# A change to a kernel

A Trainium2 kernel in raw Bass. Each change is traced through the code before it is run; then its result is given, and at the end why.

## The inputs

From the reference program:

~~~python
D_MODEL = 1024
BATCH = 1
SEQ = 512
DEPTH = 1
D_MIX = D_MODEL
MLSTM_WIDTH = D_MIX // 2
N_MLSTM_HEADS = 4
HEAD_DIM = MLSTM_WIDTH // N_MLSTM_HEADS
POOL_WIDTH = D_MIX - MLSTM_WIDTH
POOL_WINDOWS = (2, 4, 8, 16)
N_POOL_GROUPS = len(POOL_WINDOWS)
POOL_GROUP_DIM = POOL_WIDTH // N_POOL_GROUPS
CONV_WIDTH = 4
CHUNK = 64
D_FF = 2816
EPS = 1e-6
OFF_QK = 0
OFF_V = 2 * MLSTM_WIDTH
OFF_O = 3 * MLSTM_WIDTH
OFF_G = 4 * MLSTM_WIDTH
OFF_P = OFF_G + 2 * N_MLSTM_HEADS
D_IN_PROJ = OFF_P + POOL_WIDTH
kernel_name = "hymba_mlstm_pool_macaron"
_drawn_inputs = setup_inputs
def setup_inputs(seed: int = 0) -> dict:
    key = jax.random.key(seed)
    ks = jax.random.split(key, 24)
    nrm = lambda k, shape, scale: jax.random.normal(k, shape, jnp.float32) * scale
    gain = lambda k, shape: 1.0 + 0.1 * jax.random.normal(k, shape, jnp.float32)
    col_scale = jnp.ones((D_IN_PROJ,), jnp.float32).at[OFF_G:OFF_P].set(0.1)
    w_in = nrm(ks[5], (DEPTH, D_MODEL, D_IN_PROJ), D_MODEL ** -0.5) * col_scale
    b_i = nrm(ks[6], (DEPTH, N_MLSTM_HEADS), 0.1)
    b_f = jnp.linspace(3.0, 6.0, N_MLSTM_HEADS, dtype=jnp.float32)[None, :] + nrm(ks[7], (DEPTH, N_MLSTM_HEADS), 0.1)
    return {
        "x": nrm(ks[0], (BATCH, SEQ, D_MODEL), 1.0),
        "ffn1_norm": gain(ks[1], (DEPTH, D_MODEL)),
        "ffn1_w_gate": nrm(ks[2], (DEPTH, D_MODEL, D_FF), D_MODEL ** -0.5),
        "ffn1_w_up": nrm(ks[3], (DEPTH, D_MODEL, D_FF), D_MODEL ** -0.5),
        "ffn1_w_down": nrm(ks[4], (DEPTH, D_FF, D_MODEL), D_FF ** -0.5),
        "mix_norm": gain(ks[8], (DEPTH, D_MODEL)),
        "w_in": w_in,
        "b_gates": jnp.concatenate([b_i, b_f], axis=-1),
        "conv_w": nrm(ks[9], (DEPTH, CONV_WIDTH, 2 * MLSTM_WIDTH), CONV_WIDTH ** -0.5),
        "conv_b": nrm(ks[10], (DEPTH, 2 * MLSTM_WIDTH), 0.01),
        "mh_norm": gain(ks[11], (DEPTH, MLSTM_WIDTH)),
        "pool_w": nrm(ks[12], (DEPTH, N_POOL_GROUPS, POOL_GROUP_DIM, POOL_GROUP_DIM), POOL_GROUP_DIM ** -0.5),
        "pool_scale": gain(ks[13], (DEPTH, POOL_WIDTH)),
        "w_out": nrm(ks[14], (DEPTH, D_MIX, D_MODEL), D_MIX ** -0.5),
        "ffn2_norm": gain(ks[15], (DEPTH, D_MODEL)),
        "ffn2_w_gate": nrm(ks[16], (DEPTH, D_MODEL, D_FF), D_MODEL ** -0.5),
        "ffn2_w_up": nrm(ks[17], (DEPTH, D_MODEL, D_FF), D_MODEL ** -0.5),
        "ffn2_w_down": nrm(ks[18], (DEPTH, D_FF, D_MODEL), D_FF ** -0.5),
        "final_norm": gain(ks[19], (D_MODEL,)),
    }
def setup_inputs(seed=0):
    import zlib
    import numpy as np
    out = dict(_drawn_inputs(seed))
    spreads = {}
    factors = {'conv_b': 24.57}
    for name, (base, spread) in spreads.items():
        noise = np.random.default_rng([zlib.crc32(name.encode()), seed]).standard_normal(out[name].shape)
        drawn = base * np.exp(spread * noise) if base else spread * noise
        out[name] = __import__('jax').numpy.asarray(drawn.astype(out[name].dtype))
    for name, factor in factors.items():
        out[name] = (out[name] * factor).astype(out[name].dtype)
    return out
~~~

## The kernel

This version passes the check below. Parts that the changes do not touch are left out, as marked.

~~~python
from contextlib import ExitStack
import numpy as np
import concourse.bass as bass
from concourse import mybir
F32 = mybir.dt.float32
F32R = mybir.dt.float32r
I32 = mybir.dt.int32
ALU = mybir.AluOpType
ACT = mybir.ActivationFunctionType
P = 128
T = 512
D = 1024
KD = D // P
# ... lines 14 to 16 left out
TB = T // P
# ... lines 18 to 24 left out
UNIT = 8 * P
SLOTS = 4
RAWS = 2
DN_UNITS = 3
PLAIN = (4, 2)
NSP = (FB - PLAIN[0], FB - PLAIN[1])
SB = (0, NSP[0])
UPP1 = 0
DN1 = UPP1 + 2 * PLAIN[0]
MIX = DN1 + DN_UNITS * KD
QK_UNIT = [MIX + i for i in (1, 2, 3, 4, 6, 7, 9, 10)]
V_UNIT = [MIX + i for i in (5, 8, 11, 12)]
O_UNIT = MIX + 13
PL_UNIT = O_UNIT + HEADS
WO_UNIT = PL_UNIT + HEADS
UPP2 = WO_UNIT + KD
DN2 = UPP2 + 2 * PLAIN[1]
N_UNITS = DN2 + DN_UNITS * KD
SUP = (N_UNITS, N_UNITS + 2 * NSP[0])
AFTER = (DN1, DN2)
N_ROWS = N_UNITS + 2 * (NSP[0] + NSP[1])
PLAIN_BANKS = ((0, 1), (2, 3), (4, 5), (6, 1))
HALF = T // 2
KH = KD // 2
PLACE = {1: 0, 5: 1, 6: 2, 2: 3, 7: 4, 4: 5, 3: 7}
# ... lines 50 to 56 stand in the diff
MEAN_AT = (4, 5, 5, 3, 4)
V_GAIN = 0
V_CONVW = V_GAIN + 4 * KD
V_CONVB = V_CONVW + 4 * KD
V_MH = V_CONVB + KD
V_PSC = V_MH + HEADS
V_BG = V_PSC + HEADS
V_MEAN_D = V_BG + 1
V_MEAN_H = V_MEAN_D + 1
V_INV = V_MEAN_H + 1
N_VEC = V_INV + HEADS * MAXWIN
S_OFF = {0: 0, 1: 512, 3: 896, 2: 1024}
S_COLS = 1280
def build_layer(nc, weights, pool_w, x_t, vecs, consts, out):
    ctx = ExitStack()
    with ctx:
        def sb(name, shape, dt=F32):
            return ctx.enter_context(nc.sbuf_tensor(name, shape, dt))
        def sem(name):
            return ctx.enter_context(nc.semaphore(name))
        raw = sb("raw", [P, RAWS, UNIT])
        sums = sb("sums", [P, 4, T])
        w_hi = sb("w_hi", [P, SLOTS, UNIT], F32R)
        w_lo = sb("w_lo", [P, SLOTS, UNIT], F32R)
# ... lines 81 to 85 left out
        QK, VB, SC, PO, PW, NM, SEL = 0, 8, 12, 15, 17, 18, 19
        work = sb("work", [P, 5, T])
        rinv = sb("rinv", [P, T])
        vec = sb("vec", [P, N_VEC])
# ... lines 90 to 105 left out
        with ExitStack() as start_only:
            first4 = start_only.enter_context(nc.sbuf_tensor("first4", [P, KD, T], F32))
        arena = sb("arena", [P, 6, T])
        key_sum = sb("key_sum", [P, T])
        ps = ctx.enter_context(nc.psum_tensor("ps", [P, 8, T], F32))
# ... lines 111 to 120 left out
        ps_a = ps[:, 7, 0:HALF]
        ps_b = (ps[:, 4, 0:HALF], ps[:, 5, 0:HALF])
        ps_c = (ps[:, 6, 0:HALF], ps[:, 0, 0:HALF])
        XP = FB - KH
        sq, ssq = (work[:, 2], work[:, 3]), work[:, 4]
        zeros = sums[:, 0]
        probs = arena[:, 0:3].rearrange("p a n -> p (a n)")[:, 0:S_COLS]
        r_diag, t1, sqn = arena[:, 3], arena[:, 4], arena[:, 5]
        r_all = (work[:, 4], work[:, 3])
        gate_of = (work[:, 0], work[:, 1])
        pool_u = (work[:, 2], work[:, 0])
        pool_sums = ((work[:, 3], work[:, 4]), (arena[:, 0], arena[:, 1]))
        neg_m = (act_hi[0:HEADS, NM], act_lo[0:HEADS, NM])
        sel = act_hi[0:HEADS, SEL]
        p_hi = act_hi[:, SC:SC + 3].rearrange("p a n -> p (a n)")[:, 0:S_COLS]
        p_lo = act_lo[:, SC:SC + 3].rearrange("p a n -> p (a n)")[:, 0:S_COLS]
        ps_sc = ps[:, 2:5].rearrange("p a n -> p (a n)")[:, 0:S_COLS]
        ps_num, ps_col, ps_rep = ps[:, 5], ps[:, 6], ps[:, 7]
        qk_bank = (1, 4, 3)
        v_bank = (0, 7, 5, 6)
        r_bank = (2, 7, 7, 7)
        def proj_bank(i):
            return (1 + i) % 2
        raw_in = [sem(f"raw_in{i}") for i in range(RAWS)]
# ... lines 145 to 151 stand in the diff
        pool_sq = sem("pool_sq")
        sq_made, ssq_made, ssq_zero = sem("sq_made"), sem("ssq_made"), sem("ssq_zero")
        ms_made, rep_made, rinv_made = sem("ms_made"), sem("rep_made"), sem("rinv_made")
        col_step = sem("col_step")
        gate_scaled, silu_made = sem("gate_scaled"), sem("silu_made")
        prod_made, act_hi_made, act_made = sem("prod_made"), sem("act_hi_made"), sem("act_made")
        b1_made, t_step, t_hi_made, te_made, b11_made = sem("b1_made"), sem("t_step"), sem("t_hi_made"), sem("te_made"), sem("b11_made")
        blk_in = [sem(f"blk_in{i}") for i in range(4)]
        s_made = {i: sem(f"s{i}_made") for i in (1, 2, 3, 4)}
        f_hi = {i: sem(f"f_hi{i}") for i in PLACE}
        f_lo = {i: sem(f"f_lo{i}") for i in PLACE}
        p_done = {i: sem(f"p_done{i}") for i in PLACE}
        p1_copied, p5_copied, u2_copied = sem("p1_copied"), sem("p5_copied"), sem("u2_copied")
        c11_made, c12_made, c22_made = sem("c11_made"), sem("c12_made"), sem("c22_made")
        y_scaled = sem("y_scaled")
        u_made, conv0, conv_step, conv_done = sem("u_made"), sem("conv0"), sem("conv_step"), sem("conv_done")
        qk_silu, qk_hi_made, qk_made = sem("qk_silu"), sem("qk_hi_made"), sem("qk_made")
        g_dve, g_act, cm_made, cols_made = sem("g_dve"), sem("g_act"), sem("cm_made"), sem("cols_made")
        v_hi_made, v_made = sem("v_hi_made"), sem("v_made")
        o_scaled, o_made = sem("o_scaled"), sem("o_made")
        r_rep, r_copied, r_diag_made, e_made = sem("r_rep"), sem("r_copied"), sem("r_diag_made"), sem("e_made")
        sc_made, p_made, p_hi_made, p_split = sem("sc_made"), sem("p_made"), sem("p_hi_made"), sem("p_split")
        ks_step, ks_made = sem("ks_step"), sem("ks_made")
        num_made, sqn_made, t1_made, ms_h = sem("num_made"), sem("sqn_made"), sem("t1_made"), sem("ms_h")
        hcol_step, h_rep, hm_made = sem("hcol_step"), sem("h_rep"), sem("hm_made")
        mix_hi_made, mix_made = sem("mix_hi_made"), sem("mix_made")
        pu_made, win_step, pool_step, pool_done = sem("pu_made"), sem("win_step"), sem("pool_step"), sem("pool_done")
        pool_hi_made, pool_made, pm_made = sem("pool_hi_made"), sem("pool_made"), sem("pm_made")
        pw_hi_made, pw_made, pmx_hi, pmx_made = sem("pw_hi_made"), sem("pw_made"), sem("pmx_hi"), sem("pmx_made")
        zeros_made, y_made = sem("zeros_made"), sem("y_made")
        last_made, last_x, last_sq = sem("last_made"), sem("last_x"), sem("last_sq")
        gained, last_rinv, ya_made = sem("gained"), sem("last_rinv"), sem("ya_made")
        yb_made = sem("yb_made")
        block = ctx.enter_context(nc.Block())
        def scalar_of(col):
            return vec[:, col:col + 1]
        def f32(ap):
            return ap.bitcast(F32)
        def plain_x(k, part):
            spare, own = (act_hi, xg_hi) if part == 0 else (act_lo, xg_lo)
            return spare[:, XP + k] if k < KH else own[:, k]
        def factor(i, par, p):
            h = PLACE[i] + (par if i == 4 else 0)
            s = (AFTER[p] + h // 2) % SLOTS
            at = slice((h % 2) * T, (h % 2 + 1) * T)
            return w_hi[:, s, at], w_lo[:, s, at]
        def block_of(p, j):
# ... lines 199 to 204 stand in the diff
        def _(sp):
# ... lines 206 to 215 stand in the diff
                n = SUP[p] + 2 * s + j // 2
                at = slice((j % 2) * T, (j % 2 + 1) * T)
                sp.dma_start(block_of(p, j), weights[bass.ds(n, 1), :, at].rearrange("a p n -> p (a n)")
                             ).then_inc(blk_in[j], 16)
            def strassen_blocks(p):
                q = AFTER[p]
                sp.wait_ge(lo_made, q - 1)
                load_block(p, 0, 0)
                load_block(p, 0, 1)
                sp.wait_ge(lo_made, q)
                load_block(p, 0, 2)
                load_block(p, 0, 3)
                with sp.Fori(1, NSP[p]) as s:
                    sp.wait_ge(s_made[3], s + SB[p])
                    load_block(p, s, 2)
                    sp.wait_ge(f_lo[1], s + SB[p])
                    load_block(p, s, 0)
                    sp.wait_ge(f_lo[4], s + SB[p])
                    load_block(p, s, 3)
                    sp.wait_ge(f_lo[2], s + SB[p])
                    load_block(p, s, 1)
                sp.wait_ge(f_lo[1], SB[p] + NSP[p])
                sp.wait_ge(f_lo[2], SB[p] + NSP[p])
                load(q, q)
                sp.wait_ge(s_made[3], SB[p] + NSP[p])
                sp.wait_ge(f_lo[4], SB[p] + NSP[p])
                load(q + 1, q + 1)
            def units(first, end):
                loops = (end - first) // RAWS
                with sp.Fori(0, loops) as it:
                    for j in range(RAWS):
                        sp.wait_ge(lo_made, it * RAWS + (first + j - RAWS + 1))
                        load(it * RAWS + (first + j), first + j)
                for n in range(first + loops * RAWS, end):
                    sp.wait_ge(lo_made, n - RAWS + 1)
                    load(n, n)
            units(SLOTS + RAWS, DN1)
# ... lines 253 to 256 left out
            for a in range(2):
                at = slice(a * HALF, (a + 1) * HALF)
                for d, n in STORES:
                    if a == 1:
                        sp.wait_ge(y_made, d + n)
                    elif d < KH:
                        sp.wait_ge(yb_made, d + n)
                    else:
                        sp.wait_ge(ya_made, d + n - KH)
                    sp.dma_start(out[d * P:(d + n) * P, at].rearrange("(n p) t -> p n t", p=P),
                                 x[:, d:d + n, at]).then_inc(stored, 16)
            sp.wait_ge(stored, 2 * 16 * len(STORES))
        @block.tensor
        def _(pe):
            def three_passes(acc, hi, lo, m_hi, m_lo, first, last):
                pe.matmul(acc, hi, m_hi, start=first, stop=False)
                pe.matmul(acc, hi, m_lo, start=False, stop=False)
                return pe.matmul(acc, lo, m_hi, start=False, stop=last)
            def weight(n, tile):
                s = n % SLOTS
                return w_hi[:, s, tile * P:(tile + 1) * P], w_lo[:, s, tile * P:(tile + 1) * P]
            def column_block(n, seen, acc, before=None, m_hi=xg_hi, m_lo=xg_lo, plain=False, halves=False):
                if halves:
                    pe.wait_ge(early_lo, 1)
                else:
                    pe.wait_ge(lo_made, seen + 1)
                for k in range(KD):
                    if halves and k == KH:
                        pe.wait_ge(lo_made, seen + 1)
                    if before is not None:
                        before(k)
                    hi, lo = (plain_x(k, 0), plain_x(k, 1)) if plain else (m_hi[:, k], m_lo[:, k])
# ... lines 289 to 305 stand in the diff
                                   start=True, stop=True)
                return mm
            def mean_columns(stage):
                pe.wait_ge(ssq_made, KD * (stage + 1))
                for tb in range(TB):
                    mm = pe.matmul(ps_rep[:, tb:tb + 1], ssq[:, tb * P:(tb + 1) * P],
                                   scalar_of(V_MEAN_D), start=True, stop=True)
                mm.then_inc(ms_made, 1)
            def replicate(stage):
                pe.wait_ge(col_step, STEPS * (stage + 1))
                spread_columns(ps_rep, range(TB)).then_inc(rep_made, 1)
            def ffn_up(base, p, stage, mean_at, rep_at):
                def plain(f):
                    def before(unit):
                        def hook(k):
                            if unit == 0:
                                pe.wait_ge(xg_made, KD * stage + k + 1)
                            if (unit, k) == mean_at:
                                mean_columns(stage)
                            if (unit, k) == rep_at:
                                replicate(stage)
                        return hook
                    if f <= 1 and base == 0:
                        if f == 0:
                            first_units()
                        return
                    for i in range(2):
# ... lines 333 to 335 left out
                        column_block(n, n, ps[:, PLAIN_BANKS[f][i]], before(2 * f + i), plain=True, halves=n == SLOTS)
# ... lines 337 to 342 left out
                def product(i, s, par, acc, first=False):
                    pe.wait_ge(f_lo[i], s + (SB[p] + 1))
                    hi, lo = factor(i, par, p)
                    for k in range(KH):
                        at = slice(k * P, (k + 1) * P)
                        m_hi, m_lo = moving(i, k)
                        pe.matmul(acc, hi[:, at], m_hi, start=first and k == 0, stop=False, skip_group_check=True)
                        pe.matmul(acc, hi[:, at], m_lo, start=False, stop=False, skip_group_check=True)
                        mm = pe.matmul(acc, lo[:, at], m_hi, start=False, stop=k == KH - 1, skip_group_check=True)
                    mm.then_inc(p_done[i], 1)
# ... lines 353 to 392 left out
            def down_block(base, p, out_stage, d, j):
                acc = ps[:, 2 + j % 2]
                pe.wait_ge(ssq_made, d + (KD * (out_stage + 1) - 1))
                for f in range(FB):
# ... lines 397 to 401 left out
                    if f % KD == 0:
                        pe.wait_ge(lo_made, d * DN_UNITS + (base + f // KD + 1))
                    mm = three_passes(acc, *weight(n, f % KD), act_hi[:, f], act_lo[:, f],
                                      f == 0, f == FB - 1)
                    if f % KD == KD - 1 or f == FB - 1:
                        mm.then_inc(unit_used, 1)
# ... lines 408 to 411 left out
            def last_blocks():
                def mean_of_half(a):
                    for tb in range(2 * a, 2 * a + 2):
# ... lines 415 to 420 left out
                        mm = pe.matmul(ps_rep[:, tb:tb + 1], sq[1][:, at], scalar_of(V_MEAN_D), start=False, stop=True)
                    mm.then_inc(ms_made, 1)
                def spread_half(a):
                    pe.wait_ge(col_step, STEPS * (4 + a))
                    spread_columns(ps[:, 6], range(2 * a, 2 * a + 2)).then_inc(rep_made, 1)
# ... lines 426 to 429 left out
                for a in range(2):
                    at = slice(a * HALF, (a + 1) * HALF)
                    for f in range(FB):
                        n = base + f // KD
                        if a == 0 and f % KD == 0:
                            pe.wait_ge(lo_made, n + 1)
# ... lines 436 to 439 left out
                        mm = three_passes(ps[:, 3 + 2 * a, 0:HALF], *weight(n, f % KD), act_hi[:, f, at], act_lo[:, f, at],
                                          f == 0, f == FB - 1)
                    mm.then_inc(last_made, 1)
                mean_of_half(1)
                spread_half(1)
            def mixer():
                def spread(h):
                    bank = ps[:, r_bank[h]]
# ... lines 448 to 453 left out
                    for part in neg_m:
                        mm = pe.matmul(bank, sel[:, h * P:(h + 1) * P], part, start=part is neg_m[0],
                                       stop=part is neg_m[1])
                    mm.then_inc(r_rep, 1)
                def scores(h):
# ... lines 459 to 465 left out
                    for S in range(TB):
                        w = T - S * P
                        keys, queries = slice(S * P, (S + 1) * P), slice(S * P, T)
                        mm = three_passes(ps_sc[:, S_OFF[S]:S_OFF[S] + w],
# ... lines 470 to 472 left out
                    mm.then_inc(sc_made, 1)
                def values(h):
# ... lines 475 to 479 left out
                    for S in range(TB):
# ... lines 481 to 483 left out
                        three_passes(ps_num[:, S * P:T], act_hi[:, VB + S, v], act_lo[:, VB + S, v],
# ... lines 485 to 487 left out
                        mm = pe.matmul(ps_col[:, SUMW * S:SUMW * (S + 1)], key_sum[:, S * P:(S + 1) * P],
                                       ones[:, 0:SUMW], start=True, stop=True)
                    mm.then_inc(num_made, 1)
                def head_mean(h):
                    pe.wait_ge(sqn_made, h + 1)
                    pe.wait_ge(hcol_step, HSTEPS * h + 1)
                    for tb in range(TB):
                        mm = pe.matmul(ps_col[:, SUMW * TB + tb:SUMW * TB + tb + 1], sqn[:, tb * P:(tb + 1) * P],
                                       scalar_of(V_MEAN_H), start=True, stop=True)
                    mm.then_inc(ms_h, 1)
# ... lines 498 to 501 left out
                def proj(i, mean_of=None, rep_of=None):
# ... lines 503 to 517 left out
                    column_block(n, n, ps[:, proj_bank(i)], before)
                def pool_mix(i):
# ... lines 520 to 527 left out
                    three_passes(ps[:, 2 + i % 2], act_hi[:, PW, at], act_lo[:, PW, at],
                                 act_hi[:, PO + i % 2], act_lo[:, PO + i % 2], True, True).then_inc(pm_made, 1)
                pe.wait_ge(x_new, KD - 1)
                column_block(MIX, MIX, ps[:, 2], lambda k: pe.wait_ge(xg_made, KD + k + 1))
                mean_columns(1)
                for n in range(MIX + 1, O_UNIT):
                    if n in QK_UNIT:
# ... lines 535 to 537 left out
                        column_block(n, n, ps[:, qk_bank[i % 3]])
# ... lines 539 to 542 left out
                    pe.wait_ge(lo_made, n + 1)
                    for kk in range(2):
                        k = 2 * i + kk
                        wh = w_hi[:, n % SLOTS, kk * T:(kk + 1) * T]
                        wl = w_lo[:, n % SLOTS, kk * T:(kk + 1) * T]
                        for tb in range(TB):
                            xh = xg_hi[:, k, tb * P:(tb + 1) * P]
                            xl = xg_lo[:, k, tb * P:(tb + 1) * P]
                            mm = three_passes(ps[:, v_bank[tb]], xh, xl, wh, wl, k == 0, k == KD - 1)
                    mm.then_inc(unit_used, 1)
                    if i == 2:
                        pe.wait_ge(cm_made, 1)
                        pe.wait_ge(u_made, 6)
                        for what in range(2):
                            rows = arena[0:HEADS, 1 if what == 0 else 3]
                            for tb in range(TB):
                                at = 4 * (4 * what + tb)
                                mm = pe.transpose(ps[:, 3, at:at + 4], rows[:, tb * P:(tb + 1) * P],
                                                  ident[0:HEADS, 0:HEADS])
                        mm.then_inc(cols_made, 1)
# ... lines 563 to 581 left out
                def part(d, ks, first=False, last=False):
                    for k in ks:
                        if k >= HEADS:
                            pe.wait_ge(pmx_made, 2 * HEADS - k)
                        mm = three_passes(ps[:, 4 + d], *weight(WO_UNIT + d, k), act_hi[:, QK + k], act_lo[:, QK + k],
                                          first and k == ks[0], last and k == ks[-1])
                    if last:
                        mm.then_inc(unit_used, 1)
                pe.wait_ge(mix_made, HEADS)
                pe.wait_ge(lo_made, WO_UNIT + 1)
                part(0, (0, 1, 2, 3), first=True)
                pool_mix(2)
                part(0, (7, 6))
                pe.wait_ge(lo_made, WO_UNIT + 2)
                part(1, (0, 1, 2, 3, 7, 6), first=True)
                pool_mix(3)
                part(0, (5,))
                part(1, (5,))
                part(0, (4,), last=True)
                part(1, (4,), last=True)
                for d in range(2, KD):
                    n = WO_UNIT + d
                    if d >= 4:
                        pe.wait_ge(x_new, KD + d - 3)
                    column_block(n, n, ps[:, 4 + d % 4],
                                 m_hi=act_hi[:, QK:QK + KD], m_lo=act_lo[:, QK:QK + KD])
            pe.wait_ge(zeros_made, 1)
# ... lines 609 to 615 stand in the diff
            ffn_up(UPP2, 1, 2, (1, 2), (2, 0))
            ffn_down(DN2, 1, 2, KD // 4 - 1)
# ... lines 618 to 623 stand in the diff
                if not first:
                    act.wait_ge(unit_used, seen - (SLOTS - 1))
                act.activation(w_hi[:, k % SLOTS], raw[:, k % RAWS], ACT.Copy).then_inc(hi_made, 1)
            def prep_x(d, stage):
                if stage == 0:
                    act.wait_ge(x_in[d], 16)
                else:
                    act.wait_ge(x_new, KD * (stage - 1) + d + 1)
                if stage < 3:
                    hi = xg_hi[:, d] if stage == 1 else plain_x(d, 0)
                    act.activation(hi, x[:, d], ACT.Copy, scale=scalar_of(V_GAIN + stage * KD + d)
                                   ).then_inc(xhi_made, 1)
            def square_x(d, stage):
                n = KD * stage + d
                if n >= 2:
                    act.wait_ge(ssq_made, n - 1)
                act.activation(sq[n % 2], x[:, d], ACT.Square).then_inc(sq_made, 1)
            def terms_first(p, k):
                if k > 0:
                    act.wait_ge(t_step, 4 * (p * KH + k))
                act.activation(b1_sb, x[:, k], ACT.Copy, scale=scalar_of(V_GAIN + 2 * p * KD + k)).then_inc(b1_made, 1)
            def terms_hi(p, k):
                act.wait_ge(t_step, 4 * (p * KH + k) + 1)
                act.activation(xg_hi[:, k, HALF:T], tt[:, 0:HALF], ACT.Copy).then_inc(t_hi_made, 1)
                act.wait_ge(t_step, 4 * (p * KH + k) + 4)
                act.activation(xe_hi[:, :, k], tt[:, HALF:].rearrange("p (a n) -> p a n", n=HALF), ACT.Copy
                               ).then_inc(t_hi_made, 1)
            def own_block(p):
                act.wait_ge(xg_made, KD * 2 * p + KH)
                act.activation(xg_hi[:, 0:KH, 0:HALF], f32(act_hi[:, XP:FB, 0:HALF]), ACT.Copy).then_inc(b11_made, 1)
                act.activation(xg_lo[:, 0:KH, 0:HALF], f32(act_lo[:, XP:FB, 0:HALF]), ACT.Copy).then_inc(b11_made, 1)
            def ffn_up(base, p, stage):
                q = AFTER[p]
                def hi_of(i, s, par):
# ... lines 658 to 665 left out
                    act.activation(factor(i, par, p)[0], src, ACT.Copy).then_inc(f_hi[i], 1)
# ... lines 667 to 669 left out
                def act_high(f):
                    act.wait_ge(prod_made, f + (p * FB + 1))
                    hi = act_hi[:, bass.ds(f, 1)].rearrange("p a n -> p (a n)")
                    act.activation(hi, u_full, ACT.Copy).then_inc(act_hi_made, 1)
                def split_after(j):
# ... lines 675 to 680 left out
                    act.activation(w_hi[:, n % SLOTS], raw[:, n % RAWS], ACT.Copy).then_inc(hi_made, 1)
                def iteration(s, par, head=False, tail=False):
                    act.wait_ge(p_done[1], s + (SB[p] + 1))
                    act.activation(p1_sb[par], ps_b[par], ACT.Copy).then_inc(p1_copied, 1)
# ... lines 685 to 687 left out
                    act.activation(p5_sb[par], ps_c[par], ACT.Copy).then_inc(p5_copied, 1)
# ... lines 689 to 692 left out
                    if head:
                        act.wait_ge(unit_used, q - 1)
# ... lines 695 to 698 left out
                    act.activation(u2_sb[par], ps_b[par], ACT.Copy).then_inc(u2_copied, 1)
# ... lines 700 to 703 left out
                    if not tail:
                        if head:
                            act.wait_ge(unit_used, q)
# ... lines 707 to 718 left out
                if p == 0:
# ... lines 720 to 722 left out
                    act.activation(w_hi[:, 0, 0:T], raw[:, 0, 0:T], ACT.Copy).then_inc(early_hi, 1)
# ... lines 724 to 726 left out
                    act.wait_ge(unit_used, 1)
                    act.activation(w_hi[:, 0, T:], raw[:, 0, T:], ACT.Copy).then_inc(hi_made, 1)
# ... lines 729 to 741 left out
                    act.wait_ge(unit_used, q - 3)
# ... lines 743 to 745 left out
                else:
                    terms_hi(1, 3)
                    act.wait_ge(unit_used, q - 3)
# ... lines 749 to 751 left out
                act.wait_ge(unit_used, q - 2)
# ... lines 753 to 756 left out
                act.wait_ge(unit_used, q - 1)
# ... lines 758 to 772 left out
            def out_blocks(base, per, stage):
                for d in range(KD):
                    for i in range(per):
                        n = base + per * d + SLOTS + i
# ... lines 777 to 789 left out
                    if stage == 3:
                        act.wait_ge(sq_made, KD * stage + d - POOL_SQ + 1)
                        act.activation(x[:, d], x[:, d], ACT.Copy, scale=scalar_of(V_GAIN + 3 * KD + d)
                                       ).then_inc(gained, 1)
            def last_gains():
                for a in range(2):
                    at = slice(a * HALF, (a + 1) * HALF)
                    act.wait_ge(last_sq, a + 1)
                    act.activation(x[:, KD - 1, at], x[:, KD - 1, at], ACT.Copy,
                                   scale=scalar_of(V_GAIN + 4 * KD - 1)).then_inc(gained, 1)
            def mixer():
                nxt = [MIX + SLOTS]
# ... lines 802 to 808 left out
                act.activation(arena[fr, 1], arena[fr, 0], ACT.Abs, bias=vec[fr, V_BG:V_BG + 1]).then_inc(g_act, 1)
# ... lines 810 to 813 left out
                def finish_qk(i):
# ... lines 815 to 818 left out
                    act.activation(act_hi[:, QK + h + HEADS * is_k], work[:, 2 + i % 2], ACT.Copy,
                                   scale=K_SCALE if is_k else 1.0).then_inc(qk_hi_made, 1)
                def copy_r(h):
# ... lines 822 to 824 left out
                    act.activation(r_all[h % 2], ps[:, r_bank[h]], ACT.Copy).then_inc(r_copied, 1)
# ... lines 826 to 866 left out
                def probs_hi(h):
# ... lines 868 to 870 left out
                    act.activation(p_hi, probs, ACT.Copy).then_inc(p_hi_made, 1)
# ... lines 872 to 876 left out
                def mixed_hi(h):
                    act.wait_ge(hm_made, h + 1)
                    act.activation(act_hi[:, QK + h], t1, ACT.Copy).then_inc(mix_hi_made, 1)
                def pool_hi(i):
# ... lines 881 to 883 left out
                    act.activation(act_hi[:, PO + i % 2], pool_sums[i % 2][(HEADS - i) % 2], ACT.Copy).then_inc(pool_hi_made, 1)
                def pool_mixed_hi(i):
                    g = HEADS - 1 - i
                    act.wait_ge(pm_made, i + 1)
                    act.activation(act_hi[:, QK + HEADS + g], ps[:, 2 + i % 2], ACT.Copy,
                                   scale=scalar_of(V_PSC + g)).then_inc(pmx_hi, 1)
                weights_of(0)
                for tb in range(TB):
                    act.wait_ge(unit_used, V_UNIT[3] + 1)
                    act.activation(act_hi[:, VB + tb], ps[:, v_bank[tb]], ACT.Copy, scale=rcol[:, tb:tb + 1]
# ... lines 894 to 900 left out
                act.activation(act_hi[:, PW], arena[:, 4], ACT.Copy).then_inc(pw_hi_made, 1)
# ... lines 902 to 906 left out
                        probs_hi(h)
                        if h == 1:
                            split_next()
                    else:
                        square_num(0)
                    if 1 <= h < HEADS - 1:
                        weights_of(h + 1)
                    gate(h)
                    if h:
                        split_next()
                        mixed_hi(h - 1)
                        square_num(h)
                split_next()
                mixed_hi(HEADS - 1)
                split_next()
                pool_hi(0)
                split_next()
                pool_hi(1)
                pool_mixed_hi(0)
                pool_hi(2)
                split_next()
                pool_mixed_hi(1)
                pool_hi(3)
                pool_mixed_hi(2)
# ... lines 931 to 941 stand in the diff
            ffn_up(UPP1, 0, 0)
            out_blocks(DN1, DN_UNITS, 1)
            mixer()
            out_blocks(WO_UNIT, 1, 2)
            ffn_up(UPP2, 1, 2)
# ... lines 947 to 952 stand in the diff
                pool.wait_ge(x_in[d], 16)
                if d == 0:
                    pool.tensor_tensor(ssq, x[:, d], x[:, d], ALU.mult).then_inc(ssq_made, 1)
                    continue
                pool.tensor_tensor(sq[d % 2], x[:, d], x[:, d], ALU.mult).then_inc(pool_sq, 1)
                pool.wait_ge(pool_sq, d)
                pool.wait_ge(ssq_made, d)
                pool.tensor_tensor(ssq, ssq, sq[d % 2], ALU.add).then_inc(ssq_made, 1)
            pool.wait_ge(const_in, 16 * 3)
            pool.wait_ge(unit_used, DN1 + 1)
            pool.dma_start(arena[:, 4], pool_w).then_inc(pw_in, 16)
            for h in range(HEADS):
                pool.wait_ge(r_copied, h + 1)
                if h == 0:
                    pool.wait_ge(cols_made, 1)
                else:
                    pool.wait_ge(e_made, h)
                for S in range(TB):
                    at = slice(S * P, (S + 1) * P)
                    ins = pool.tensor_tensor(r_diag[:, at], r_all[h % 2][:, at], mask[:], ALU.add)
                ins.then_inc(r_diag_made, 1)
                pool.wait_ge(p_made, h + 1)
                if h >= 1:
                    pool.wait_ge(num_made, h)
# ... lines 977 to 1003 left out
        def _(dve):
            def split_lo(k, seen):
                dve.wait_ge(hi_made, seen + 1)
                dve.tensor_tensor(w_lo[:, k % SLOTS], raw[:, k % RAWS], f32(w_hi[:, k % SLOTS]),
                                  ALU.subtract).then_inc(lo_made, 1)
            def split_xg(d, stage):
                dve.wait_ge(xhi_made, KD * stage + d + 1)
                hi, lo = (xg_hi[:, d], xg_lo[:, d]) if stage == 1 else (plain_x(d, 0), plain_x(d, 1))
                dve.scalar_tensor_tensor(lo, x[:, d], scalar_of(V_GAIN + stage * KD + d),
                                         f32(hi), ALU.mult, ALU.subtract).then_inc(xg_made, 1)
# ... lines 1014 to 1076 left out
            def ffn_up(base, p, stage):
# ... lines 1078 to 1109 left out
                def plain_gate(f):
                    if f > 0:
                        dve.wait_ge(prod_made, p * FB + f)
                    dve.wait_ge(unit_used, base + 2 * f + 1)
                    dve.tensor_tensor(g_full, ps[:, PLAIN_BANKS[f][0]], rinv[:], ALU.mult).then_inc(gate_scaled, 1)
                def plain_product(f):
                    dve.wait_ge(silu_made, f + (p * FB + 1))
                    dve.wait_ge(unit_used, base + 2 * f + 2)
                    if f > 0:
                        dve.wait_ge(act_made, p * FB + f)
                    dve.tensor_tensor(u_full, ps[:, PLAIN_BANKS[f][1]], g_full, ALU.mult).then_inc(prod_made, 1)
# ... lines 1121 to 1172 left out
                if p == 0:
                    terms(0, 0)
                    dve.wait_ge(early_hi, 1)
                    dve.tensor_tensor(w_lo[:, 0, 0:T], raw[:, 0, 0:T], f32(w_hi[:, 0, 0:T]), ALU.subtract).then_inc(early_lo, 1)
                    inverse_rms(stage)
                    terms_lo(0, 0)
                    dve.wait_ge(hi_made, SLOTS + 1)
                    dve.tensor_tensor(w_lo[:, 0, T:], raw[:, 0, T:], f32(w_hi[:, 0, T:]), ALU.subtract).then_inc(lo_made, 1)
# ... lines 1181 to 1236 left out
            def out_blocks(base, per, stage, acc_of, scaled):
                for d in range(KD if stage < 3 else KD - 1):
                    n = base + per * d
                    for i in range(per - 1):
                        if n + SLOTS + i < N_UNITS:
                            split_lo(n + SLOTS + i, n + SLOTS + i)
                    dve.wait_ge(unit_used, n + per)
# ... lines 1244 to 1250 left out
                    if n + SLOTS + per - 1 < N_UNITS:
                        split_lo(n + SLOTS + per - 1, n + SLOTS + per - 1)
# ... lines 1253 to 1260 left out
            def mixer():
                nxt = [MIX + SLOTS]
# ... lines 1263 to 1270 left out
                def gates_in():
                    dve.tensor_tensor(arena[0:36, 0], ps[0:36, 2], rinv[0:36, :], ALU.mult).then_inc(g_dve, 1)
                    dve.wait_ge(g_dve, 1)
                    dve.tensor_scalar(lf[fr], gsc[fr], vec[fr, V_BG:V_BG + 1], 0.0, ALU.add, ALU.min).then_inc(g_dve, 1)
                    dve.tensor_scalar(gsc[R], gsc[R], vec[R, V_BG:V_BG + 1], None, ALU.add).then_inc(g_dve, 1)
# ... lines 1276 to 1314 left out
                for n in range(MIX + 1, V_UNIT[2]):
                    if n in QK_UNIT:
                        i = QK_UNIT.index(n)
                        dve.wait_ge(unit_used, n + 1)
                        dve.tensor_tensor(work[:, i % 2], ps[:, qk_bank[i % 3]], rinv[:], ALU.mult).then_inc(u_made, 1)
# ... lines 1320 to 1331 left out
                dve.tensor_copy(cols[:], ps[:, 3, 0:2 * TB * HEADS]).then_inc(cols_made, 1)
# ... lines 1333 to 1338 left out
                def gate(h):
                    dve.wait_ge(unit_used, O_UNIT + h + 1)
                    dve.tensor_tensor(gate_of[h % 2], ps[:, proj_bank(h)], rinv[:], ALU.mult).then_inc(o_scaled, 1)
# ... lines 1342 to 1384 left out
                def pool_in(i):
                    dve.wait_ge(unit_used, PL_UNIT + i + 1)
                    dve.tensor_tensor(pool_u[i % 2], ps[:, proj_bank(HEADS + i)], rinv[:], ALU.mult).then_inc(pu_made, 1)
                def pool_mean(i):
# ... lines 1389 to 1392 left out
                    inv = vec[:, V_INV + MAXWIN * g:V_INV + MAXWIN * (g + 1)]
# ... lines 1394 to 1404 left out
                def pool_mixed_lo(i):
                    g = HEADS - 1 - i
                    dve.wait_ge(pmx_hi, i + 1)
                    dve.scalar_tensor_tensor(act_lo[:, QK + HEADS + g], ps[:, 2 + i % 2], scalar_of(V_PSC + g),
# ... lines 1409 to 1411 left out
                for tb in range(TB):
                    dve.wait_ge(v_hi_made, tb + 1)
                    dve.scalar_tensor_tensor(act_lo[:, VB + tb], ps[:, v_bank[tb]], rcol[:, tb:tb + 1],
# ... lines 1415 to 1470 left out
                pool_mixed_lo(3)
                clear_squares(2)
                assert nxt[0] == WO_UNIT + SLOTS
            def last_block():
                d = KD - 1
                for a in range(2):
                    at = slice(a * HALF, (a + 1) * HALF)
                    dve.wait_ge(last_made, a + 1)
                    dve.tensor_tensor(work[:, 0, at], ps[:, 3 + 2 * a, 0:HALF], rinv[:, at], ALU.mult).then_inc(y_scaled, 1)
                    dve.wait_ge(y_scaled, 2 * KD + a)
                    dve.scalar_tensor_tensor(x[:, d, at], work[:, 0, at], 0.5, x[:, d, at],
                                             ALU.mult, ALU.add).then_inc(last_x, 1)
                    dve.wait_ge(last_x, a + 1)
                    if a == 0:
                        dve.wait_ge(ssq_made, 4 * KD - 2)
                    dve.tensor_tensor(sq[1][:, at], x[:, d, at], x[:, d, at], ALU.mult).then_inc(last_sq, 1)
                    inverse_rms(3 + a, slice(2 * a, 2 * a + 2))
                    dve.wait_ge(rep_made, 4 + a)
                    if a == 0:
                        dve.tensor_copy(rinv[:, at], ps[:, 6, at]).then_inc(last_rinv, 1)
                        for k in range(KH):
                            dve.wait_ge(gained, k + 1)
                            dve.tensor_tensor(x[:, k, at], x[:, k, at], ps[:, 6, at], ALU.mult).then_inc(yb_made, 1)
                for d in range(KD):
# ... lines 1495 to 1502 stand in the diff
                    dve.wait_ge(vec_in, 16)
                split_xg(k, 0)
            dve.wait_ge(const_in, 16 * 3)
            for d in range(POOL_SQ, KD):
                add_square(d, 0)
            ffn_up(UPP1, 0, 0)
            out_blocks(DN1, DN_UNITS, 1, lambda d: ps[:, 2 + d % 2], True)
            mixer()
            out_blocks(WO_UNIT, 1, 2, lambda d: ps[:, 4 + d % 4], False)
            ffn_up(UPP2, 1, 2)
            out_blocks(DN2, DN_UNITS, 3, lambda d: ps[:, 2 + d % 2], True)
            last_block()
def _blocks(w):
    rows, cols = w.shape
    return w.reshape(rows // P, P, cols // P, P).transpose(2, 1, 0, 3).reshape(cols // P, P, rows)
def _blocks_by_k(units):
    n = len(units)
    by_k = units.reshape(n, P, KD, P).transpose(2, 1, 0, 3)
    return by_k.reshape(KD // 2, 2, P, n * P).transpose(0, 2, 1, 3).reshape(KD // 2, P, 2 * n * P)
def kernel(**inputs):
    import concourse.bacc as bacc
    from concourse.bass_utils import run_bass_kernel_spmd
    a = {k: np.asarray(v) for k, v in inputs.items()}
    def ffn(p, plain):
# ... lines 1527 to 1549 left out
    first = _blocks_by_k(plain1[:SLOTS])
    weights = np.concatenate([first, plain1[SLOTS:], down1, *mixer(), plain2, down2, rest1, rest2])
    assert weights.shape[0] == N_ROWS
    pool_w = a["pool_w"][0].transpose(1, 0, 2).reshape(P, HEADS * P)
    vecs = np.zeros((P, N_VEC), np.float32)
    def columns(at, v):
        vecs[:, at:at + v.size // P] = v.reshape(-1, P).T
    for i, g in enumerate((a["ffn1_norm"][0], a["mix_norm"][0], a["ffn2_norm"][0], a["final_norm"])):
        columns(V_GAIN + KD * i, g)
    vecs[:, V_CONVW:V_CONVB] = a["conv_w"][0].reshape(4, KD, P).transpose(2, 1, 0).reshape(P, 4 * KD)
# ... lines 1560 to 1562 left out
    vecs[0:HEADS, V_BG] = a["b_gates"][0, 0:HEADS]
    vecs[32:32 + HEADS, V_BG] = a["b_gates"][0, HEADS:]
    vecs[:, V_MEAN_D], vecs[:, V_MEAN_H] = 1.0 / D, 1.0 / P
    for g, win in enumerate(WINDOWS):
        at = V_INV + MAXWIN * g
        vecs[:, at:at + MAXWIN] = (1.0 / np.minimum(np.arange(1, MAXWIN + 1), win)).astype(np.float32)
    causal = np.arange(P)[:, None] <= np.arange(P)[None, :]
    consts = np.stack([np.eye(P), np.ones((P, P)), np.where(causal, 0.0, -1e30)]).astype(np.float32)
    arrays = {"weights": weights, "pool_w": pool_w, "x_t": a["x"][0].T, "vecs": vecs, "consts": consts}
# ... lines 1572 to 1578 left out
~~~

## The check

Each version is built for the chip and then run in the instruction-level simulator with its race detector on. The run must end, and the outputs must be finite and agree with the reference within bounds. A version can fail by a data race, a semaphore race, a deadlock, NaN or inf, wrong values, a read of memory that it has not written, or a refusal by the build. The simulator fills memory that was never written with NaN and refuses most reads of bytes that still belong to an earlier tile. The race detector takes semaphore waits and drains, with what follows from them, as order. Queue order serves between TensorE's matmuls and transposes, except in the row-tile case below; on another engine it does not order a compute instruction's write after an earlier compute instruction's read, whatever the distance. It also counts as data races, when nothing orders them, two engines on one PSUM bank and 32-partition quadrant, reads included; two matmuls from different row tiles of one tiling mode into one bank and quadrant; and two Pool instructions in which different Q7 cores both read or both write the same 16 partitions, the cores being counted from each operand's start partition. A wait on an engine's compute instruction covers its earlier compute instructions. Most reads of SBUF or PSUM bytes last written under another tensor's name are refused, padding included.

## Change 1, to the kernel above

~~~diff
--- before.py
+++ after.py
@@ -50,7 +50,7 @@
 T_OF = {7: 0, 6: 1, 4: 2}
 STORES = ((0, 2), (2, 2), (4, 2), (6, 1), (7, 1))
 POOL_SQ = 4
-WARMUPS = 5
+WARMUPS = 4
 SUMW = 64
 STEPS = 10
 HSTEPS = STEPS + 3
@@ -145,7 +145,7 @@
         x_in = [sem(f"x_in{i}") for i in range(KD)]
         first_in = [sem(f"first_in{i}") for i in range(KD)]
         vec_in, const_in, pw_in, stored = sem("vec_in"), sem("const_in"), sem("pw_in"), sem("stored")
-        first_hi, first_lo = sem("first_hi"), sem("first_lo")
+        zero_hi, first_hi, first_lo = sem("zero_hi"), sem("first_hi"), sem("first_lo")
         early_hi, early_lo, half_used = sem("early_hi"), sem("early_lo"), sem("half_used")
         hi_made, lo_made, unit_used = sem("hi_made"), sem("lo_made"), sem("unit_used")
         x_new, xhi_made, xg_made = sem("x_new"), sem("xhi_made"), sem("xg_made")
@@ -199,6 +199,10 @@
             return raw[:, (AFTER[p] + j // 2) % RAWS, (j % 2) * T:(j % 2 + 1) * T]
         def first_w(tensor, k):
             return tensor[:, 0:SLOTS, k * P:(k + 1) * P]
+        def first_high(k):
+            if k == 0:
+                return zero_hi, 1
+            return (first_hi, k) if k < KD - SLOTS else (hi_made, k - KD + SLOTS + 1)
         def loads_of(n):
             return n // RAWS - 1
         @block.sync
@@ -206,10 +210,12 @@
             def load(n, k):
                 sp.dma_start(raw[:, k % RAWS], weights[bass.ds(n, 1)].rearrange("a p n -> p (a n)")
                              ).then_inc(raw_in[k % RAWS], 16)
-            sp.dma_start(vec[:], vecs).then_inc(vec_in, 16)
             for k in range(KD):
+                if k == 0:
+                    sp.dma_start(x[:, k], x_t[k * P:(k + 1) * P]).then_inc(x_in[k], 16)
                 sp.dma_start(first4[:, k], weights[k // 2, :, (k % 2) * T:(k % 2 + 1) * T]).then_inc(first_in[k], 16)
-                sp.dma_start(x[:, k], x_t[k * P:(k + 1) * P]).then_inc(x_in[k], 16)
+                if k > 0:
+                    sp.dma_start(x[:, k], x_t[k * P:(k + 1) * P]).then_inc(x_in[k], 16)
             load(SLOTS, SLOTS)
             load(SLOTS + 1, SLOTS + 1)
             def load_block(p, s, j):
@@ -289,17 +295,31 @@
                     mm = three_passes(acc, *weight(n, k), hi, lo, k == 0, k == KD - 1)
                 mm.then_inc(unit_used, 1)
             def first_units():
-                for k in range(KD):
+                def acc(n):
+                    return ps[:, n]
+                for k in range(KD - 1):
+                    pe.wait_ge(xhi_made, k + 1)
+                    pe.wait_ge(*first_high(k))
+                    for n in range(SLOTS):
+                        pe.matmul(acc(n), weight(n, k)[0], plain_x(k, 0), start=k == 0, stop=False)
+                    pe.wait_ge(*((first_lo, k + 1) if k < KD - SLOTS else (lo_made, k - KD + SLOTS + 1)))
+                    for n in range(SLOTS):
+                        pe.matmul(acc(n), weight(n, k)[1], plain_x(k, 0), start=False, stop=False)
                     pe.wait_ge(xg_made, k + 1)
-                    pe.wait_ge(*((first_lo, k + 1) if k < KD - SLOTS else (lo_made, k - KD + SLOTS + 1)))
-                    if k == 6:
-                        mean_columns(0)
                     for n in range(SLOTS):
-                        mm = three_passes(ps[:, n], *weight(n, k), plain_x(k, 0), plain_x(k, 1), k == 0, k == KD - 1)
+                        mm = pe.matmul(acc(n), weight(n, k)[0], plain_x(k, 1), start=False, stop=False)
                         if k == KH - 1 and n == 0:
                             mm.then_inc(half_used, 1)
-                        if k == KD - 1:
-                            mm.then_inc(unit_used, 1)
+                    if k == 0:
+                        pe.wait_ge(const_in, 16 * 3)
+                    if k == KD - 2:
+                        mean_columns(0)
+                for k in range(KD - 1, KD):
+                    pe.wait_ge(xg_made, k + 1)
+                    pe.wait_ge(lo_made, k - KD + SLOTS + 1)
+                    for n in range(SLOTS):
+                        mm = three_passes(acc(n), *weight(n, k), plain_x(k, 0), plain_x(k, 1), False, True)
+                        mm.then_inc(unit_used, 1)
             def spread_columns(dst, blocks):
                 for tb in blocks:
                     mm = pe.matmul(dst[:, tb * P:(tb + 1) * P], ycol[:, tb:tb + 1].broadcast_to([P, P]), ident[:],
@@ -609,7 +629,6 @@
             for _ in range(WARMUPS):
                 pe.matmul(ps_rep[:, 0:HALF], zeros[:, 0:P], zeros[:, 0:HALF], start=True, stop=True)
             pe.wait_ge(vec_in, 16)
-            pe.wait_ge(const_in, 16 * 3)
             ffn_up(UPP1, 0, 0, None, (4, 1))
             ffn_down(DN1, 0, 0, KD // 4)
             mixer()
@@ -618,6 +637,7 @@
             last_blocks()
         @block.scalar
         def _(act):
+            act.dma_start(vec[:], vecs).then_inc(vec_in, 16)
             act.preload_act_table_set("silu_and_others")
             def split_hi(k, seen, loads, first=False):
                 act.wait_ge(raw_in[k % RAWS], loads * 16)
@@ -931,11 +951,12 @@
                 pool_mixed_hi(3)
                 assert nxt[0] == WO_UNIT + SLOTS
             for k in range(KD):
-                act.wait_ge(first_in[k], 16)
-                act.activation(first_w(w_hi, k), first4[:, k].rearrange("p (a n) -> p a n", n=P), ACT.Copy
-                               ).then_inc(first_hi if k < KD - SLOTS else hi_made, 1)
                 if k == 0:
                     act.wait_ge(vec_in, 16)
+                else:
+                    act.wait_ge(first_in[k], 16)
+                    act.activation(first_w(w_hi, k), first4[:, k].rearrange("p (a n) -> p a n", n=P), ACT.Copy
+                                   ).then_inc(first_hi if k < KD - SLOTS else hi_made, 1)
                 prep_x(k, 0)
             for d in range(POOL_SQ, KD):
                 square_x(d, 0)
@@ -947,6 +968,7 @@
             out_blocks(DN2, DN_UNITS, 3)
         @block.gpsimd
         def _(pool):
+            pool.wait_ge(x_in[0], 16)
             for i, t in enumerate((ident, ones, mask)):
                 pool.dma_start(t[:], consts[i]).then_inc(const_in, 16)
             for d in range(POOL_SQ):
@@ -1495,8 +1517,10 @@
                     dve.wait_ge(gained, d + 1 if d < KD - 1 else KD + 1)
                     dve.tensor_tensor(x[:, d, at], x[:, d, at], ps[:, 6, at], ALU.mult).then_inc(y_made, 1)
             dve.memset(zeros, 0.0).then_inc(zeros_made, 1)
+            dve.wait_ge(first_in[0], 16)
+            dve.tensor_copy(first_w(w_hi, 0), first4[:, 0].rearrange("p (a n) -> p a n", n=P)).then_inc(zero_hi, 1)
             for k in range(KD):
-                dve.wait_ge(*((first_hi, k + 1) if k < KD - SLOTS else (hi_made, k - KD + SLOTS + 1)))
+                dve.wait_ge(*first_high(k))
                 dve.tensor_tensor(first_w(w_lo, k), first4[:, k].rearrange("p (a n) -> p a n", n=P), f32(first_w(w_hi, k)),
                                   ALU.subtract).then_inc(first_lo if k < KD - SLOTS else lo_made, 1)
                 if k == 0:
~~~

### Trace

1. The hunks, in order:
   - WARMUPS goes from 5 to 4, changing the `ps_rep` (bank 7) warm-up matmuls.
   - New semaphore `zero_hi`.
   - New helper `first_high(k)`, over `zero_hi`, `first_hi` and `hi_made`.
   - Sync: the `vec` load leaves this queue, and for k=0 the x load precedes the `first4` load.
   - `first_units`: reordered passes over banks 0 to 3, new waits, `half_used` moved, `mean_columns(0)` moved after k=6, and a `const_in` wait after k=0.
   - PE prologue: the `const_in` wait is removed.
   - ACT: it issues the `vec` DMA.
   - ACT loop: no copy for k=0.
   - Pool: a wait on `x_in[0]` before the constant DMAs.
   - DVE: `tensor_copy` of `first4[:, 0]` into `first_w(w_hi, 0)` with `zero_hi`, and the loop wait becomes `first_high(k)`.

2. Warm-ups. Four matmuls with `start=True, stop=True` write bank 7 columns 0 to 255 after `zeros_made`. `mean_columns` restarts the columns it writes, with `start=True`. No count depends on the number of warm-ups. Closed.

3. Semaphore counts. ACT now executes `then_inc(first_hi if k < KD - SLOTS else hi_made, 1)` for k=1..7. That gives `first_hi` 1, 2, 3 at k=1, 2, 3 and `hi_made` 1..4 at k=4..7. `first_high(k)` returns (`zero_hi`, 1) at 0, (`first_hi`, k) at 1..3, and `hi_made` k-3, so 1 at k=4 and 4 at k=7. Each value is met exactly by the copy of that k. A stale `first_hi, k + 1` would ask for 4, which is never reached; both printed waits on it were converted. `hi_made` still ends the prologue at 4, so `dve.wait_ge(hi_made, SLOTS + 1)` still means unit 4. One engine increments each of the three. The printed declarations come to fewer than the 256 semaphores on the core, of which some are reserved, so one more likely has room.

4. Sync and vec. `x_in[k]` and `first_in[k]` are one semaphore per transfer, each waited at its full 16, so issue order carries nothing. `vec` is loaded once, from ACT, which may issue plain DMAs. Its readers wait: PE by `pe.wait_ge(vec_in, 16)`, ACT by `act.wait_ge(vec_in, 16)` at k=0 ahead of `prep_x(0, 0)`, DVE by `dve.wait_ge(vec_in, 16)` ahead of `split_xg(0, 0)`. Pool's printed prologue reads only x, `sq` and `ssq`. Closed.

5. The new DVE copy. Shapes: `first4[:, 0]` as [P, 4, 128] into `w_hi[:, 0:4, 0:128]`, both SBUF, one input. The destination type is F32R, as for the DVE writes of `w_lo`. `dve.wait_ge(first_in[0], 16)` covers the DMA. The next DVE instruction reads `w_hi`; is that same-engine read-after-write ordered? The Trainium skill's VectorE page says the DRAIN does not make it safe and a semaphore does. `first_high(0)` makes DVE wait for `zero_hi` 1, raised by the copy itself. Closed.
   Would the numbers change? The low part is `first4 - f32(w_hi)`, computed from whatever high part was stored, so the split stays consistent if an F32R output is rounded. The Trainium skill does not say how the DVE rounds to this type. If it rounded nothing, the low part of this one K block would be zero, a precision loss confined to one of eight blocks.

6. First-unit passes, k=0. `pe.wait_ge(xhi_made, 1)` orders `plain_x(0, 0)` = `act_hi[:, XP]`, written by ACT. `zero_hi` 1 orders `w_hi`. Four matmuls start banks 0 to 3 with `start=True`. `first_lo` 1 orders `w_lo`, then four matmuls with `start=False`. `xg_made` 1 orders `plain_x(0, 1)`, then four more.
   k=3: `xhi_made` 4, `first_hi` 3, `first_lo` 4, `xg_made` 4.
   k=4: `xhi_made` 5, `hi_made` 1, `lo_made` 4-8+4+1 = 1, `xg_made` 5; the moving tile is now `xg_hi[:, 4]`.
   k=6: `hi_made` 3, `lo_made` 3, `xg_made` 7.
   k=7, the second loop: `xg_made` 8, `lo_made` 4. No direct high wait stands here, so is `w_hi` tile 7 covered? DVE raises `lo_made` 4 only after waiting for `hi_made` 4, and `xg_made` 8 follows `xhi_made` 8. Covered.

7. Accumulation. Does any bank lose or repeat a term? The PSUM page says `first_mm` clears bits over the whole bank of the quadrants written. Only the first matmul of each bank at k=0 has `start=True`, and the four banks are distinct. Each k gives hi·hi, lo·hi and hi·lo once: 21 matmuls per bank for k=0..6, plus 3 at k=7 with `False, True`, where only the last has stop. `mean_columns` goes to bank 7, so open groups in 0 to 3 are untouched. Only the summation order changes. Closed.

8. Slot reuse. `half_used` now follows the hi·lo matmul at k=3, n=0. By then slot 0 tiles 0..3 of `w_hi` have had their last read, and the `w_lo` reads precede it on PE. The waiter is in left-out lines near `early_hi`, which overwrites `w_hi[:, 0, 0:T]`, exactly those tiles. The DVE reads of those tiles, and the new DVE write, precede `first_lo` 4, which PE awaited, so `half_used` implies them. `unit_used` 1..4 come at k=7 in n order, after every other read of the slots; `act.wait_ge(unit_used, 1)` before `w_hi[:, 0, T:]` still holds.

9. Does `mean_columns(0)` between k=6 and k=7 deadlock? It needs `ssq_made` 8. Pool gives 1..4 from x alone. ACT's `square_x(d, 0)`, d=4..7, waits for `ssq_made` 3..6, and DVE's `add_square` comes after its eight-trip split loop. Neither printed loop waits on PE: ACT needs `first_in`, `x_in`, `vec_in`; DVE needs `first_in[0]`, `first_high`, `vec_in`, `xhi_made`, `const_in`. So 8 arrives without PE's k=7. The early half of unit 4 rests on `half_used`, already raised at k=3, so DVE can reach `inverse_rms` without a cycle.

10. Constants. Pool waits for `x_in[0]`, which Sync issues first without a wait, then sends three DMAs to reach 48. PE waits for 48 after the k=0 matmuls. Is `ident` read by PE before that? The first reader is `spread_columns`, through `replicate` at (4, 1), after `first_units`; the f=0 branch with `base == 0` always calls it (UPP1 = 0). Warm-ups use `zeros`, and the mean uses `vec`. DVE's `const_in` wait is kept. Closed.

11. The space of `first4`. `arena` and `key_sum` are allocated after `first4` is released, so they can lie over it. Could a write there meet the new DVE read of `first4[:, 0]`? That read precedes the DVE subtracts on the same engine. Pool's DMA to `arena[:, 4]` waits for `unit_used` DN1 + 1. ACT, before its feed-forward work, has waited for `ssq_made` 6 in `square_x(7, 0)`, which DVE raises after the whole loop, and a wait on an engine's compute instruction covers its earlier compute instructions. ACT no longer reads `first4[:, 0]`, so dropping its `first_in[0]` wait leaves no reader uncovered. Closed.

12. Weighing. No fault was found. The riskiest new access is PE's read of `w_hi` tile 0, now written by DVE, closed by `if k == 0: return zero_hi, 1` with PE's wait on it; the later ACT overwrite of slot 0 is closed by `half_used` at k=3. What remains uncertain is the rounding of the DVE's F32R copy and waits in left-out lines. The forecast is a pass.

Verdict before the run: it passes the check (chance of passing: 91 in 100).

### Result

The version passed the check.

## Why change 1 passed

A near version failed with a semaphore race:

~~~text
SemaphoreRace: Activation (I-3454) increments semaphore 122:first_hi from 1 to 2 and is not ordered after DVE (I-4662)'s wait for it >= 1, which can be met by DVE (I-4660) (incremented it to 1) and also by this update: on hardware the wait may pass after either.
~~~

From that version to this one:

~~~diff
--- before.py
+++ after.py
@@ -146,5 +146,5 @@
         first_in = [sem(f"first_in{i}") for i in range(KD)]
         vec_in, const_in, pw_in, stored = sem("vec_in"), sem("const_in"), sem("pw_in"), sem("stored")
-        first_hi, first_lo = sem("first_hi"), sem("first_lo")
+        zero_hi, first_hi, first_lo = sem("zero_hi"), sem("first_hi"), sem("first_lo")
         early_hi, early_lo, half_used = sem("early_hi"), sem("early_lo"), sem("half_used")
         hi_made, lo_made, unit_used = sem("hi_made"), sem("lo_made"), sem("unit_used")
@@ -200,4 +200,8 @@
         def first_w(tensor, k):
             return tensor[:, 0:SLOTS, k * P:(k + 1) * P]
+        def first_high(k):
+            if k == 0:
+                return zero_hi, 1
+            return (first_hi, k) if k < KD - SLOTS else (hi_made, k - KD + SLOTS + 1)
         def loads_of(n):
             return n // RAWS - 1
@@ -296,5 +300,5 @@
                 for k in range(KD - 1):
                     pe.wait_ge(xhi_made, k + 1)
-                    pe.wait_ge(*((first_hi, k + 1) if k < KD - SLOTS else (hi_made, k - KD + SLOTS + 1)))
+                    pe.wait_ge(*first_high(k))
                     for n in range(SLOTS):
                         pe.matmul(acc(n), weight(n, k)[0], plain_x(k, 0), start=k == 0, stop=False)
@@ -1515,7 +1519,7 @@
             dve.memset(zeros, 0.0).then_inc(zeros_made, 1)
             dve.wait_ge(first_in[0], 16)
-            dve.tensor_copy(first_w(w_hi, 0), first4[:, 0].rearrange("p (a n) -> p a n", n=P)).then_inc(first_hi, 1)
+            dve.tensor_copy(first_w(w_hi, 0), first4[:, 0].rearrange("p (a n) -> p a n", n=P)).then_inc(zero_hi, 1)
             for k in range(KD):
-                dve.wait_ge(*((first_hi, k + 1) if k < KD - SLOTS else (hi_made, k - KD + SLOTS + 1)))
+                dve.wait_ge(*first_high(k))
                 dve.tensor_tensor(first_w(w_lo, k), first4[:, k].rearrange("p (a n) -> p a n", n=P), f32(first_w(w_hi, k)),
                                   ALU.subtract).then_inc(first_lo if k < KD - SLOTS else lo_made, 1)
~~~

The riskiest place is the high half of K block 0. DVE now makes it, while ACT still makes blocks 1 to 7, and neither engine waits for the other there. `first_high(0)` returns `zero_hi, 1`, and in the printed code only DVE's `tensor_copy` raises `zero_hi`. `first_hi` then counts ACT's copies 1, 2, 3 alone, waited as `first_hi, k`.

In the near version the DVE copy ended in `.then_inc(first_hi, 1)`, and the wait for block 0 was `first_hi, k + 1`, so >= 1. The message names DVE I-4660 as the increment to 1, ACT I-3454 as the increment from 1 to 2, and DVE I-4662 as the wait that either can meet. ACT's copy of block 1 needs only `first_in[1]` and ACT's own earlier work, so it may come first. The wait would then pass on block 1 while block 0 is unfinished. PE's wait in `first_units` had the same form, though the message does not name it.

The deciding rule is behind the message: an increment that a wait does not count, but that could meet it in place of one that it counts, must be ordered after the wait or after the increments that the wait counts, and ACT's was ordered after neither. The total of four increments was right, and only their owners made it ambiguous.

The trace in hindsight. The forecast was right. Step 3 decided it: "One engine increments each of the three", with every threshold matched to its own block.

Step 3 is false in "both printed waits on it were converted". The kernel before the change had one printed wait on `first_hi`, DVE's. PE waited there on `first_lo` or `lo_made`, and its `first_hi` wait is new.

Steps 6 and 7 recount correctly: `hi_made` 1 at k=4 and 3 at k=6, and 21 plus 3 matmuls per bank.

Steps 8, 9 and 11 rested partly on left-out lines: the wait on `half_used` and the body of `add_square`. The pass settles those orders for the simulator. It also settles that the F32R copy of step 5 stays within the bounds, though not how a chip rounds it.

To carry over. When one producer of a counted series moves to another engine, check that each wait value can be met only by the intended increment. If the two engines are unordered and a wait can be met by either's increment, give the moved item its own semaphore, which shifts the counts of the items after it by one, or order the increments.
